# A change to a kernel

A Trainium2 kernel in raw Bass. Each change is traced through the code before it is run; then its result is given, and at the end why.

## The inputs

From the reference program:

~~~python
D_MODEL = 1024
BATCH = 1
SEQ = 512
DEPTH = 1
HEAD_DIM = 64
FOX_HEADS = 8
FOX_W = FOX_HEADS * HEAD_DIM
CONV_WIDTH = 512
CONV_K = 3
NSA_HEADS = 8
NSA_KV_GROUPS = 2
NSA_W = NSA_HEADS * HEAD_DIM
NSA_KV_W = NSA_KV_GROUPS * HEAD_DIM
CMP_LEN = 32
CMP_STRIDE = 16
SEL_LEN = 64
SEL_TOP = 16
WIN = 512
Q_BLOCK = 128
D_FF = 2816
FFN_CONV_K = 3
N_BRANCH = 3
EPS = 1e-6
NEG_INF = -1e30
FORCE_BONUS = 1e4
IN_SIZES = (D_MODEL, D_MODEL, D_MODEL,
            FOX_W, FOX_W, FOX_W, FOX_HEADS,
            CONV_WIDTH, CONV_WIDTH, CONV_WIDTH,
            NSA_W,
            NSA_KV_W, NSA_KV_W,
            NSA_KV_W, NSA_KV_W,
            NSA_KV_W, NSA_KV_W,
            NSA_HEADS * 3)
IN_DIM = sum(IN_SIZES)
FOX_F_OFFSET = 3 * D_MODEL + 3 * FOX_W
kernel_name = 'hybrid_fox_shortconv_nsa_block'
~~~

The reference program's inputs, by name, type and shape:

~~~text
x: float32 [1, 512, 1024]
norm_mix_g: float32 [1, 1024]
w_in: float32 [1, 1024, 7456]
b_in: float32 [1, 7456]
cmp_pe_k: float32 [1, 32, 64]
cmp_w1_k: float32 [1, 2048, 64]
cmp_w2_k: float32 [1, 64, 64]
cmp_pe_v: float32 [1, 32, 64]
cmp_w1_v: float32 [1, 2048, 64]
cmp_w2_v: float32 [1, 64, 64]
sc_conv_w: float32 [1, 3, 512]
w_br_a: float32 [1, 512, 1024]
w_br_b: float32 [1, 512, 1024]
w_br_c: float32 [1, 512, 1024]
w_o: float32 [1, 1024, 1024]
norm_ffn_g: float32 [1, 1024]
w_up: float32 [1, 1024, 5632]
ffn_conv_w: float32 [1, 3, 2816]
w_down: float32 [1, 2816, 1024]
norm_final_g: float32 [1024]
~~~

## The kernel

This version passes the check below. Parts that the changes do not touch are left out, as marked.

~~~python
import concourse.bass as bass
from concourse import mybir
from contextlib import ExitStack
D_MODEL = 1024
SEQ = 512
HEAD_DIM = 64
FOX_HEADS = 8
NSA_HEADS = 8
BR_W = 512
D_FF = 2816
CMP_LEN = 32
CMP_STRIDE = 16
EPS = 1e-6
NEG = -8e30
SCALE = HEAD_DIM ** -0.5
P128 = 128
KT = D_MODEL // P128
QT = SEQ // P128
FT = D_FF // P128
PAIRS = FOX_HEADS // 2
CH = KT * P128
O_GA, O_GB, O_GC = 0, D_MODEL, 2 * D_MODEL
O_FQ = 3 * D_MODEL
O_FK = O_FQ + BR_W
O_FV = O_FK + BR_W
O_FF = O_FV + BR_W
O_CB = O_FF + FOX_HEADS
O_CC = O_CB + BR_W
O_CX = O_CC + BR_W
O_NQ = O_CX + BR_W
O_KC = O_NQ + BR_W
O_VC, O_KS, O_VS, O_KW, O_VW = (O_KC + P128 * n for n in range(1, 6))
O_NG = O_VW + P128
C_GATE = 0
C_FQ, C_FK = 24, 28
C_CB, C_CC, C_CX = 32, 36, 40
# ... lines 37 to 66 left out
N_BLK = SEQ // CMP_STRIDE
CZ_W = 2 * N_BLK + 2
HALF_R = CMP_STRIDE // 2
P_LEN = [P128 * (i + 1) for i in range(QT)]
P_OFF = [0, 128, 384, 768]
P_ALL = sum(P_LEN)
T_LEN = [SEQ - P128 * j for j in range(QT)]
T_OFF = [0, 512, 1024, 896]
def hybrid_block(nc, x, norm_mix_g, w_in, b_in, cmp_pe_k, cmp_w1_k, cmp_w2_k, cmp_pe_v, cmp_w1_v,
                 cmp_w2_v, sc_conv_w, w_br_a, w_br_b, w_br_c, w_o, norm_ffn_g, w_up, ffn_conv_w,
                 w_down, norm_final_g, out):
    F = mybir.dt.float32
    R = mybir.dt.float32r
# ... lines 80 to 86 left out
    with ExitStack() as ctx:
        def sb(name, shape, dt=F, scope=ctx):
            return scope.enter_context(nc.sbuf_tensor(name, shape, dt))
        def sem(name):
            return ctx.enter_context(nc.semaphore(name))
# ... lines 92 to 119 left out
        br_hi = sb("br_hi", [P128, 2 * PAIRS, SEQ], R)
        br_lo = sb("br_lo", [P128, 2 * PAIRS, SEQ], R)
# ... lines 122 to 126 left out
        vn = sb("vn", [P128, 2, 2, QT, P128], R, att)
# ... lines 128 to 135 left out
        pt_lo = sb("pt_lo", [P128, 2, P_ALL], R, att)
        pt_hi = sb("pt_hi", [P128, 2, P_ALL], R, att)
# ... lines 138 to 153 left out
        vc = sb("vc", [P128, 2, P128], R, att)
        cz = sb("cz", [P128, 2, HALF_R, CZ_W], F, att)
        hid_s = sb("hid_s", [HEAD_DIM, 2, CZ_W], F, att)
        hid_t = sb("hid_t", [HEAD_DIM, 2, 2 * N_BLK], F, att)
        hid_b = sb("hid_b", [HEAD_DIM, 2], F, att)
        hid_k = sb("hid_k", [HEAD_DIM, 2 * N_BLK], F, att)
        alibi = sb("alibi", [P128, 2, SEQ], F, att)
        pad_att = sb("pad_att", [P128, 16], F, att)
        with ExitStack() as s:
# ... lines 163 to 176 left out
            w1 = sb("w1", [P128, 2, HALF_R, 2, HEAD_DIM], F, s)
            w2k = sb("w2k", [HEAD_DIM, 2, P128], F, s)
            w2v = sb("w2v", [HEAD_DIM, HEAD_DIM], F, s)
            hid_v = sb("hid_v", [HEAD_DIM, 2, 2, 2 * N_BLK], F, s)
        with ExitStack() as s:
            g_c = sb("g_c", [P128, KT, SEQ], F, s)
            mix = sb("mix", [P128, KT, SEQ], F, s)
            c_hi = sb("c_hi", [P128, PAIRS, SEQ], R, s)
            c_lo = sb("c_lo", [P128, PAIRS, SEQ], R, s)
            g_a = sb("g_a", [P128, SEQ], F, s)
            g_b = sb("g_b", [P128, SEQ], F, s)
            o_s = sb("o_s", [P128, SEQ], F, s)
            o_t = sb("o_t", [P128, SEQ], F, s)
# ... lines 190 to 207 left out
        S = [ctx.enter_context(nc.psum_tensor(f"s_bank{n}", [P128, SEQ], F)) for n in range(5)]
        O = ctx.enter_context(nc.psum_tensor("o_bank", [P128, SEQ], F))
        Z = [ctx.enter_context(nc.psum_tensor(f"z_bank{n}", [P128, SEQ], F)) for n in range(2)]
        banks = [*S, O, *Z]
# ... lines 212 to 238 left out
        v2_ready = sem("v2_ready"); v2_hi = sem("v2_hi"); v2_lo = sem("v2_lo")
# ... lines 240 to 249 left out
        pt_ready = sem("pt_ready")
        pt_hi_done = sem("pt_hi_done")
        pt_lo_done = sem("pt_lo_done")
        pv_s_done = sem("pv_s_done")
        pv_done = sem("pv_done")
        o_hi_done = sem("o_hi_done"); o_lo_done = sem("o_lo_done")
        o_saved = sem("o_saved"); o_sum = sem("o_sum"); o_mid = sem("o_mid")
        cz_ready = sem("cz_ready"); hid_done = sem("hid_done"); hid_ready = sem("hid_ready"); hid_sum = sem("hid_sum")
        gelu_done = sem("gelu_done")
        cmp_done = sem("cmp_done"); cmp_hi = sem("cmp_hi"); cmp_lo = sem("cmp_lo")
# ... lines 260 to 278 left out
        x_bank = [S[4], O, Z[0], S[3], S[0], S[1], S[2], Z[1]]
        v2_bank = x_bank[0:QT]
        def pt_part(tile, b):
            if b < 4:
                return tile[:, b // 2, SEQ * (b % 2):SEQ * (b % 2) + SEQ], S[b][:, :]
            return tile[:, :, 2 * SEQ:P_ALL], S[4][:, :].rearrange("p (a q) -> p a q", a=2)
# ... lines 285 to 288 left out
        def load_v2_part(queue, n, logits):
            k0, k1 = V2_K[n]
            to = raw[:, n % 2, 0:V2_W * (k1 - k0)].rearrange("p (k m) -> p k m", m=V2_W)
            if logits:
                cols, done = ((V2_V, O_FF, FOX_HEADS), (V2_V + FOX_HEADS, O_NG, 3 * NSA_HEADS)), lg_loaded[n]
            else:
                cols, done = ((0, O_VS, P128), (P128, O_VW, P128)), raw_loaded[n % 2]
            for c, o, m in cols:
                queue.dma_start(to[:, :, c:c + m], w_k[:, k0:k1, o:o + m]).then_inc(done, 16)
        @block.sync
        def _(sp):
# ... lines 300 to 309 left out
            def load_nq(n, slot, t):
                raw_free(n)
                for g in range(2):
                    sp.dma_start(view(slot, KT)[:, :, 64 * g:64 * g + 64],
                                 w_k[:, :, ds(O_NQ + 256 * g + HEAD_DIM * t, HEAD_DIM)]).then_inc(raw_loaded[slot], 16)
# ... lines 315 to 321 left out
            rows = [(0, 32, b_in[O_GA:O_FV]), (C_CB, 12, b_in[O_CB:O_NQ]),
# ... lines 323 to 330 left out
            for c, n, src in rows:
                sp.dma_start(rows1[c:c + n, :], src.rearrange("(r m) -> r m", m=P128)).then_inc(rows_loaded, 16)
            for g in range(2):
                sp.dma_start(rows1[C_NQ:C_NQ + PAIRS, 64 * g:64 * g + 64],
                             b_in[O_NQ + 256 * g:O_NQ + 256 * g + 256].rearrange("(r m) -> r m", m=HEAD_DIM)) \
                    .then_inc(rows_loaded, 16)
            sp.dma_start(rows1[C_PEK:C_PEK + CMP_LEN, 0:HEAD_DIM], cmp_pe_k[0]).then_inc(rows_loaded, 16)
            sp.dma_start(rows2[C_PEV:C_PEV + CMP_LEN, 0:HEAD_DIM], cmp_pe_v[0]).then_inc(rows_loaded, 16)
# ... lines 339 to 365 left out
            def fox_loads(i, last):
                n = N_FOX + 6 * i
                def load_w1(b):
                    for s in range(2):
                        for h in range(2):
                            sp.dma_start(w1[64 * s:64 * s + 64, b, ds(2 * i, 2), h, :],
                                         (cmp_w1_k, cmp_w1_v)[b][0].rearrange("(h s r d) m -> h s d r m", h=2, s=2, d=HEAD_DIM)
# ... lines 373 to 382 left out
                if last:
# ... lines 384 to 401 left out
            def load_yc(n, m):
                raw_free(n)
                for g in range(2):
                    sp.dma_start(view(n % 2, 4)[64 * g:64 * g + 64, :, :],
                                 w_br[2].rearrange("(g t d) n -> g d t n", g=2, d=HEAD_DIM)[g, :, :, P128 * m:P128 * (m + 2)]) \
# ... lines 407 to 462 left out
            for t in range(QT):
                for h, done in enumerate((y_low, y_high)):
                    sp.wait_ge(done, t + 1)
                    cols = slice(BR_W * h, BR_W * h + BR_W)
                    sp.dma_start(out_v[:, t, cols], y_out[:, t, cols]).then_inc(y_stored, 16)
            sp.wait_ge(y_stored, 32 * QT)
        @block.gpsimd
        def _(pool):
            def split_lo(slot, n, wide=CH):
                pool.wait_ge(hi_split, n + 1)
                pool.tensor_tensor(w_lo[:, slot, 0:wide], raw[:, slot, 0:wide], w_hi[:, slot, 0:wide].bitcast(F), ALU.subtract) \
                    .then_inc(lo_split, 1)
            pool.memset(rows1[:, HEAD_DIM:P128], 0.0).then_inc(rows_zero, 1)
            pool.memset(rows2[:, HEAD_DIM:P128], 0.0).then_inc(rows_zero, 1)
# ... lines 477 to 509 left out
            with pool.Fori(0, PAIRS) as i:
                n = N_FOX + 6 * i
                split_lo(0, n + 1)
                split_lo(1, n + 2)
                pool.wait_ge(masked, i + 1)
                pool.wait_ge(fbias_loaded, 16 * i + 16)
                for a in range(2):
                    pool.tensor_tensor(f_diag[:, a, :, :], f_bias[:, a, :].rearrange("p (t m) -> p t m", m=P128),
                                       tri[:, :].rearrange("p (o m) -> p o m", o=1).to_broadcast([P128, QT, P128]), ALU.add) \
                        .then_inc(diag_ready, 1)
                split_lo(0, n + 3)
                pool.wait_ge(vf_lo, QT)
# ... lines 522 to 528 stand in the diff
                split_lo(0, n + 5)
                split_lo(1, n + 6)
            assert N_NSA % 2 == 1 and N_END % 2 == 0
            for n in range(N_CMP + 1, N_NSA + 2):
                split_lo(n % 2, n)
            for a in range(2):
                pool.iota(alibi[:, a, :], [[1, SEQ]], base=P128 - SEQ, channel_multiplier=-1,
                          allow_small_or_imprecise_dtypes=True).then_inc(alibi_ready, 1)
            pool.wait_ge(alibi_ready, 2)
            pool.affine_select(out=alibi[:, :, :], in_=alibi[:, :, :], compare_op=ALU.is_ge, fill=64 * NEG,
                               base=SEQ - P128, pattern=[[0, 2], [-1, SEQ]], channel_multiplier=1).then_inc(alibi_ready, 1)
# ... lines 540 to 544 left out
            for m in range(KT):
                split_lo((N_WO + m + 2) % 2, N_WO + m + 2)
                if m:
                    pool.wait_ge(sq_done, m + 1)
                    pool.wait_ge(acc_done, m - 1)
                    pool.tensor_tensor(x_acc[:, :], x_acc[:, :], x_sq[:, m % 2, :], ALU.add).then_inc(acc_done, 1)
# ... lines 551 to 554 left out
            pool.tensor_tensor(last_lo[:, :], last_raw[:, :], last_hi[:, :].bitcast(F), ALU.subtract).then_inc(last_lo_done, 1)
            split_lo(1, N_END - 1)
        @block.tensor
        def _(pe):
            def mm3(out, w, r, first, last, onto=False):
                pe.matmul(out, w[0], r[0], start=first, stop=False, skip_group_check=onto)
                pe.matmul(out, w[0], r[1], start=False, stop=False, skip_group_check=onto)
                return pe.matmul(out, w[1], r[0], start=False, stop=last, skip_group_check=onto)
# ... lines 563 to 566 left out
            def project(slot, z, n, z_count, act=(h_hi, h_lo), ready=None):
                pe.wait_ge(z_free[z], z_count)
                pe.wait_ge(lo_split, n + 1)
                for k in range(KT):
                    if ready:
                        pe.wait_ge(ready, k + 1)
                    mm = mm3(Z[z][:, :], wt(slot, k), (act[0][:, k, :], act[1][:, k, :]), k == 0, k == KT - 1)
                mm.then_inc(tile_done, 1)
            def branch(slot, z, n, z_count, br, k0):
                pe.wait_ge(z_free[z], z_count)
                pe.wait_ge(lo_split, n + 1)
                for k in range(PAIRS):
                    mm = mm3(Z[z][:, :], wt(slot, k0 + k), (br_hi[:, br + k, :], br_lo[:, br + k, :]), k == 0, k == PAIRS - 1)
                mm.then_inc(tile_done, 1)
            def scores(kh, kl, pair, saved=None):
                def qk(tiles):
                    for part in range(3):
                        for a, i, place in tiles:
                            rows, toks = slice(64 * a, 64 * a + 64), slice(P128 * i, P128 * i + P128)
                            bank, col = place
                            mm = pe.matmul(banks[bank][:, col:col + P_LEN[i]], (q_hi, q_hi, q_lo)[part][rows, toks],
                                           (kh, kl, kh)[part][rows, 0:P_LEN[i]], start=(part == 0), stop=(part == 2))
                            if part == 2 and i != 2:
                                mm.then_inc(scored, 1)
# ... lines 591 to 599 left out
                else:
# ... lines 601 to 606 left out
                    pe.wait_ge(scored, 6 * pair + 3)
                    qk((t0[1], t1[0]))
            def transposes(pair):
                def pt(a, j, bank, col):
                    for i in range(j, QT):
                        mm = pe.transpose(S[bank][:, col + P128 * (i - j):col + P128 * (i - j + 1)],
                                          p_f[:, a, P_OFF[i] + P128 * j:P_OFF[i] + P128 * (j + 1)], ident[:, :])
                    return mm
                for a in range(2):
                    pe.wait_ge(normed, 2 * pair + a + 1)
                    pt(a, 0, 2 * a, 0).then_inc(pt_ready, 1)
                    pt(a, 1, 2 * a + 1, 0)
                    pt(a, 3, 2 * a + 1, T_LEN[1]).then_inc(pt_ready, 1)
# ... lines 620 to 632 stand in the diff
            def x_tile(k, t):
                return pe.transpose(x_bank[k][:, P128 * t:P128 * t + P128], x_n[:, t, P128 * k:P128 * k + P128], ident[:, :])
            pe.wait_ge(consts, 3)
            for t in range(QT - 1):
                pe.wait_ge(x_normed, t + 1)
                for k in range(KT - 1):
                    x_tile(k, t)
            pe.wait_ge(rows_loaded, 16 * 12)
            pe.transpose(Z[1][:, 0:N_COLS1], rows1[:, :], ident[0:N_COLS1, 0:N_COLS1])
            pe.transpose(Z[1][:, P128:P128 + N_COLS2], rows2[:, :], ident[0:N_COLS2, 0:N_COLS2]).then_inc(cols_t, 1)
            for k in range(KT - 1):
# ... lines 644 to 647 left out
            for t in range(QT):
                mm = x_tile(KT - 1, t)
            mm.then_inc(x_t, 1)
            for n, (k0, k1) in enumerate(V2_K):
                pe.wait_ge(lo_split, n + 1)
                for k in range(k0, k1):
# ... lines 654 to 657 left out
                    for t in range(QT):
                        if k == 0:
                            pe.wait_ge(h_lo_done, t + 1)
                        toks = slice(P128 * t, P128 * t + P128)
                        mm = mm3(v2_bank[t][:, 0:V2_W], (h_hi[:, k, toks], h_lo[:, k, toks]), w, k == 0, k == KT - 1)
                mm.then_inc(tile_done, 1)
            for n in range(N_V2, N_FOX):
                pe.wait_ge(lo_split, n + 1)
                for kk in range(2):
                    k = 2 * (n - N_V2) + kk
                    w = [p[:, n % 2, BR_W * kk:BR_W * kk + BR_W] for p in (w_hi, w_lo)]
                    for t in range(QT):
                        if k == 0 and t == QT - 1:
                            pe.wait_ge(v2_ready, 1)
                        toks = slice(P128 * t, P128 * t + P128)
                        mm = mm3(S[t][:, :], (h_hi[:, k, toks], h_lo[:, k, toks]), w, k == 0, k == KT - 1)
                mm.then_inc(tile_done, 1)
                if n == N_V2:
                    pe.wait_ge(lg_ready, QT)
                    for t in range(QT):
                        mm = pe.transpose(Z[1][0:32, P128 * t:P128 * t + P128], lg_t[:, t, :], ident[:, :])
                    mm.then_inc(fg_t, 1)
            project(1, 0, N_FOX, Z_FOX[0])
            with pe.Fori(0, PAIRS) as i:
# ... lines 682 to 687 left out
                pe.wait_ge(pt_lo_done, 5 * i + 1)
                pe.wait_ge(o_lo_done, i + 1)
# ... lines 690 to 700 left out
            for b in range(2):
                pe.wait_ge(cz_ready, 6 * b + 6)
                for r in range(HALF_R):
                    mm = pe.matmul(S[1 + b][:, 0:CZ_W], w1[:, b, r, :, :].rearrange("p h m -> p (h m)"), cz[:, b, r, :],
                                   start=(r == 0), stop=(r == HALF_R - 1))
                mm.then_inc(hid_done, 1)
            project(N_NSA % 2, 0, N_NSA, Z_NSA[0])
            pe.wait_ge(gelu_done, 1)
            for g in range(2):
                mm = pe.matmul(S[4][:, N_BLK * g:N_BLK * g + N_BLK], w2k[:, g, :], hid_k[:, N_BLK * g:N_BLK * g + N_BLK],
                               start=True, stop=True)
            mm.then_inc(cmp_done, 1)
            pe.wait_ge(gelu_done, 5)
            for g in range(2):
                mm = pe.matmul(O[:, 64 * g:64 * g + 64], hid_v[:, g, :, :].rearrange("p d c -> p (d c)"), w2v[:, :], start=True, stop=True)
            mm.then_inc(cmp_done, 1)
            def nsa_pair(i, first):
                n, z = N_NSA + 8 * i, 5 * i
                z0, z1 = Z_NSA[0] + z, Z_NSA[1] + z
                if not first:
# ... lines 721 to 723 left out
                pe.wait_ge(pt_lo_done, 5 * (PAIRS + 2 * i) + 1)
                pe.wait_ge(o_lo_done, PAIRS + i + 1)
                pe.wait_ge(cmp_lo, 3)
                scores(nk_hi[:, 2, :], nk_lo[:, 2, :], PAIRS + 2 * i)
                for t in range(QT):
                    toks = slice(P128 * t, P128 * t + P128)
                    to = (S[0], O)[t // 2][:, P_LEN[1] + P128 * (t % 2):P_LEN[1] + P128 * (t % 2) + P128]
                    pe.matmul(to, q_hi[:, toks], kc[:, :, :].rearrange("p s c -> p (s c)"), start=True, stop=False)
                    mm = pe.matmul(to[:, 0:2 * N_BLK], q_lo[:, toks], kc_hi, start=False, stop=True)
                mm.then_inc(c_scored, 1)
# ... lines 734 to 739 left out
                for t in range(QT):
                    mm = pe.transpose(O[:, P128 * t:P128 * t + P128], c_d[:, t, :, :].rearrange("p d c -> p (d c)"), ident[:, :])
                mm.then_inc(c_t, 1)
                project(1, 1, n + 4, z1 + 2)
                pe.wait_ge(c_t_lo, i + 1)
                for a, to in enumerate((O, S[0])):
                    pe.matmul(to[:, :], vc[:, a, :], c_pt[:, :], start=True, stop=False)
                product(vn[:, 0, :, :, :], PAIRS + 2 * i, (False, False), (False, True)).then_inc(pv_s_done, 1)
# ... lines 748 to 753 left out
                product(vn[:, 1, :, :, :], PAIRS + 2 * i + 1, (False, True), (True, True)).then_inc(pv_done, 1)
# ... lines 755 to 758 left out
            for kind, m in MIX_ORDER:
# ... lines 760 to 762 left out
                else:
                    pe.wait_ge(lo_split, n + 1)
                    for mt in range(2):
                        pe.wait_ge(z_free[tau % 2], Z_MIX[tau % 2] + tau // 2)
                        for k in range(PAIRS):
                            pe.wait_ge(o_lo_done, PAIRS + k + 1 + 1)
                            mm = mm3(Z[tau % 2][:, :], wt(n % 2, k, 4, P128 * mt), (c_hi[:, k, :], c_lo[:, k, :]),
                                     k == 0, k == PAIRS - 1)
                        mm.then_inc(tile_done, 1)
                        tau += 1
                n += 1
            for m in range(KT):
                project((N_WO + m) % 2, m % 2, N_WO + m, Z_WO[m % 2] + m // 2, (br_hi, br_lo),
# ... lines 776 to 778 left out
            pe.matmul(S[4][:, :], ones[:, :], x_acc[:, :], start=True, stop=True).then_inc(ss_done, 1)
# ... lines 780 to 783 left out
            def down(j, t, h, whi, wlo, first, last):
                toks, cols = slice(P128 * t, P128 * t + P128), slice(BR_W * h, BR_W * h + BR_W)
                return mm3(banks[2 * t + h][:, :], (act_hi[:, j, toks], act_lo[:, j, toks]), (whi[:, cols], wlo[:, cols]), first, last,
                           j >= FT // 2)
            for j in range(FT - 2):
# ... lines 789 to 791 left out
                for t in range(QT):
                    for h in range(2):
# ... lines 794 to 797 left out
                        mm = down(j, t, h, w_hi[:, n % 2, :], w_lo[:, n % 2, :], j == 0, j == FT // 2 - 1)
                        if j == FT // 2 - 1 and (t, h) != (QT - 1, 1):
                            mm.then_inc(down_half, 1)
                mm.then_inc(tile_done, 1)
# ... lines 802 to 810 left out
        def _(act):
            def split_hi(slot, n, tiles):
# ... lines 813 to 817 left out
                if tiles:
                    act.wait_ge(tile_done, tiles)
                act.activation(w_hi[:, slot, 0:wide], raw[:, slot, 0:wide], ACT.Copy).then_inc(hi_split, 1)
            def split_hi_in_loop(slot, loads, tiles):
                act.wait_ge(raw_loaded[slot], 32 * loads)
                act.wait_ge(tile_done, tiles)
                act.activation(w_hi[:, slot, :], raw[:, slot, :], ACT.Copy).then_inc(hi_split, 1)
            def evac_hi(dst, src, done, bias=0.0):
                act.activation(dst, src, ACT.Identity, bias=bias).then_inc(done, 1)
            def exponentials(pair, a):
                act.wait_ge(neg_ready, pair + 1)
# ... lines 829 to 831 left out
            def pt_high(pair):
                for b in range(5):
                    act.wait_ge(pt_ready, 5 * pair + b + 1)
                    dst, src = pt_part(pt_hi, b)
                    act.activation(dst, src, ACT.Copy).then_inc(pt_hi_done, 1)
# ... lines 837 to 845 left out
            split_hi(0, 0, 0)
            act.wait_ge(cols_ready, 2)
            for k in range(KT):
                act.wait_ge(x_t, k + 1)
                act.activation(h_hi[:, k, :], x_bank[k][:, :], ACT.Copy, scale=cols1[:, C_GMIX + k:C_GMIX + k + 1]).then_inc(h_hi_done, 1)
                if k == 4:
                    split_hi(1, 1, 0)
            split_hi(0, 2, 1)
            split_hi(1, 3, 2)
            split_hi(0, 4, 3)
            act.wait_ge(v2_ready, 3)
# ... lines 857 to 863 stand in the diff
            act.activation(lg_t[:, :, FOX_HEADS:], lg_t[:, :, FOX_HEADS:], ACT.Tanh, scale=0.5).then_inc(ng_tanh, 1)
            split_hi(1, 5, 4)
            act.wait_ge(fe_step, 1)
            act.activation(fe[:, :], fe[:, :], ACT.Exp).then_inc(fe_step, 1)
            act.wait_ge(fe_step, 2)
            act.activation(fe[:, :], fe[:, :], ACT.Ln, bias=1.0).then_inc(fe_step, 1)
            split_hi(0, 6, 5)
            split_hi(1, 7, 6)
            split_hi(0, 8, N_FOX)
            act.activation(act_cell[:, 5:6], eps_c[:, :], ACT.Exp)
            for t in range(QT):
                act.wait_ge(vf_ready, t + 1)
                act.activation(fv_hi[:, t, :], v_f[:, t, :], ACT.Copy).then_inc(vf_hi, 1)
            def gate_c(m, z, tiles):
                act.wait_ge(tile_done, tiles)
# ... lines 879 to 883 left out
            def fox_pair(i, last):
# ... lines 885 to 900 left out
                act.activation(conv_u[:, :], conv_t[:, 2:SEQ + 2], ACT.Copy, scale=cols1[:, ds(C_SC + 8 + i, 1)]).then_inc(conv_w2, 1)
                act.wait_ge(tile_done, T + 6)
                evac_hi(nk_hi[:, i, :], Z[1][:, :], nk_hi_done, cols1[:, ds(C_NK + i, 1)])
                split_hi_in_loop(0, L + 8, T + 6)
                act.wait_ge(conv_step, 3 * i + 3 + 1)
                act.activation(br_hi[:, PAIRS + i, :], conv_c[:, :], ACT.Copy).then_inc(conv_hi, 1)
                pt_high(i)
                if last:
                    act.wait_ge(vpad, 4 * PAIRS)
                    gate_c(4, 0, T_CMP + 1)
                    split_hi(N_NSA % 2, N_NSA, T_CMP + 1)
                else:
                    fox_q(i + 1)
# ... lines 914 to 920 stand in the diff
            fox_pair(PAIRS - 1, True)
            gate_c(5, 1, T_CMP + 2)
            split_hi((N_NSA + 1) % 2, N_NSA + 1, T_NSA)
            act.activation(act_cell[:, 1:2], eps_c[:, :], ACT.Gelu_apprx_tanh)
            for b, dst in enumerate(([(hid_k[:, :], slice(0, 2 * N_BLK))],
                                     [(hid_v[:, g, d, N_BLK * g:N_BLK * g + N_BLK], slice(N_BLK * g, N_BLK * g + N_BLK))
                                      for g in range(2) for d in range(2)])):
                act.wait_ge(hid_sum, 2 * b + 2)
                for d, cols in dst:
                    act.activation(d, hid_t[:, b, cols], ACT.Gelu_apprx_tanh, bias=hid_b[:, b:b + 1]).then_inc(gelu_done, 1)
            act.activation(act_cell[:, 2:3], eps_c[:, :], ACT.Exp)
            def nsa_q(i):
                T, L = T_NSA + 10 * i, 4 * i + N_NSA // 2
                act.wait_ge(tile_done, T + 1)
                evac_hi(q_hi[:, :], Z[0][:, :], q_hi_done, cols1[:, ds(C_NQ + i, 1)])
                split_hi_in_loop(1, L + 2, T + 1)
            nsa_q(0)
            act.wait_ge(cmp_done, 1)
            act.activation(kc_hi, S[4][:, 0:2 * N_BLK], ACT.Copy).then_inc(cmp_hi, 1)
# ... lines 940 to 946 stand in the diff
                if not first:
                    split_hi_in_loop(0, L + 2, T)
                    nsa_q(i)
                def tanh_gate(dst, z, col):
                    act.activation(dst, Z[z][:, :], ACT.Tanh, bias=half_b[:, col], scale=0.5).then_inc(z_free[z], 1)
                act.wait_ge(z_free[1], z1 - 1)
                act.wait_ge(tile_done, T + 2)
                tanh_gate(g_a[:, :], 1, ds(2 * i, 1))
                split_hi_in_loop(0, L + 3, T + 2)
                exponentials(PAIRS + 2 * i, 0)
                exponentials(PAIRS + 2 * i, 1)
# ... lines 958 to 966 left out
                act.activation(c_pt[:, :], O[:, :], ACT.Copy).then_inc(c_t_hi, 1)
# ... lines 968 to 972 left out
                act.activation(o_s[:, :], S[0][:, :], ACT.Copy).then_inc(o_saved, 1)
                exponentials(PAIRS + 2 * i + 1, 0)
                exponentials(PAIRS + 2 * i + 1, 1)
                act.wait_ge(gb_used, 2 * i + 1 + 1)
                act.wait_ge(tile_done, T + 7)
                tanh_gate(g_b[:, :], 0, ds(8 + 2 * i + 1, 1))
                split_hi_in_loop(0, L + 5, T + 7)
                split_hi_in_loop(1, L + 5, T + 9)
                pt_high(PAIRS + 2 * i + 1)
                act.wait_ge(tile_done, T + 10)
                tanh_gate(g_c[:, i, :], 1, ds(16 + i, 1))
# ... lines 984 to 990 stand in the diff
            def mix_high(m):
                act.wait_ge(mix_done, m + 1)
                act.activation(br_hi[:, m, :], mix[:, m, :], ACT.Copy, scale=0.5).then_inc(mix_hi, 1)
            n, tau = N_MIX, 0
            pending = []
            for kind, m in MIX_ORDER:
                split_hi((n + 1) % 2, n + 1, T_MIX + tau)
                for mt in pending:
                    mix_high(mt)
                pending = []
# ... lines 1001 to 1011 left out
            for m in range(KT):
                split_hi((N_WO + m) % 2, N_WO + m + 2, T_WO + m + 1)
                act.wait_ge(z_free[m % 2], Z_WO[m % 2] + m // 2 + 1)
                act.activation(h_hi[:, m, :], x2[:, m, :], ACT.Copy, scale=cols1[:, C_GFFN + m:C_GFFN + m + 1]).then_inc(xg_hi, 1)
# ... lines 1016 to 1019 left out
            act.activation(rstd[:, :], S[4][:, :], ACT.Sqrt, bias=eps_c[:, :], scale=1.0 / D_MODEL).then_inc(rs_sqrt, 1)
            split_hi(N_UP % 2, N_UP + 2, T_UP + 1)
            act.activation(act_cell[:, 3:4], eps_c[:, :], ACT.Silu)
            def up_pair(i):
# ... lines 1024 to 1028 left out
                act.activation(u_c[:, :], u_t[:, 2:SEQ + 2], ACT.Copy, scale=cols2[:, ds(C_FFN + 2 * FT + i, 1)]).then_inc(u_w2, 1)
# ... lines 1030 to 1036 left out
                act.activation(act_hi[:, i, :], u_c[:, :], ACT.Copy).then_inc(act_hi_done, 1)
# ... lines 1038 to 1045 left out
            act.activation(last_hi[:, :], last_raw[:, :], ACT.Copy).then_inc(last_hi_done, 1)
# ... lines 1047 to 1055 left out
            def scale_low(t):
                act.wait_ge(y_gained, t + 1)
                act.wait_ge(y_rs, t + 1)
                act.activation(y_out[:, t, 0:BR_W], y_out[:, t, 0:BR_W], ACT.Copy, scale=stat[:, 3, t:t + 1]).then_inc(y_low, 1)
# ... lines 1060 to 1067 left out
        def _(dve):
            def sub_lo(dst, src, bias, hi, done):
                dve.scalar_tensor_tensor(dst, src, bias, hi.bitcast(F), ALU.add, ALU.subtract).then_inc(done, 1)
            def pt_low(pair):
                for b in range(5):
                    dve.wait_ge(pt_hi_done, 5 * pair + b + 1)
                    if b == 0:
                        dve.wait_ge(pt_ready, 5 * pair + 5)
                    dst, src = pt_part(pt_lo, b)
                    hi, _ = pt_part(pt_hi, b)
                    dve.tensor_tensor(dst, src, hi.bitcast(F), ALU.subtract).then_inc(pt_lo_done, 1)
# ... lines 1079 to 1082 left out
            def mask_tile(a, i, k0, k1, bias, top, at=score_at):
                bank, col, _ = at[a, i]
                return dve.tensor_tensor_reduce(p_f[:, a, P_OFF[i] + k0:P_OFF[i] + k1], banks[bank][:, col + k0:col + k1],
                                                bias, SCALE, -3e38, ALU.add, ALU.max, top)
            def wait_scores(pair, a, i, at=score_at):
                n = at[a, i][2]
                if (a, i) in ((0, 3), (0, 2), (1, 3), (1, 2), (0, 1)):
                    dve.wait_ge(scored, 6 * pair + n)
                    dve.memset(wait_cell[:, n - 1:n], 0.0)
            def invert(pair, a):
                dve.wait_ge(exp_done, 8 * pair + 4 * a + 4)
# ... lines 1094 to 1099 left out
            for done in (pt_lo_done, o_lo_done, masked, conv_step, conv_lo, gb_used, act_lo_done, u_step):
                dve.sem_inc(done, 1)
            dve.memset(eps_c[:, :], EPS).then_inc(eps_ready, 1)
            for t in range(QT):
# ... lines 1104 to 1107 left out
                for p in range(parts):
                    cols = slice(D_MODEL // parts * p, D_MODEL // parts * (p + 1))
                    dve.tensor_scalar(x_n[:, t, cols], x_in[:, t, cols], stat[:, 3, t:t + 1], None, ALU.mult).then_inc(x_normed, 1)
# ... lines 1111 to 1113 left out
            for k in range(KT):
                dve.wait_ge(h_hi_done, k + 1)
                dve.scalar_tensor_tensor(h_lo[:, k, :], x_bank[k][:, :], cols1[:, C_GMIX + k:C_GMIX + k + 1],
                                         h_hi[:, k, :].bitcast(F), ALU.mult, ALU.subtract).then_inc(h_lo_done, 1)
            dve.wait_ge(cols_ready, 1)
            dve.tensor_scalar(half_b[:, :], cols1[:, C_GATE:C_GATE + 24], 0.5, None, ALU.mult)
            dve.wait_ge(small_loaded, 16 * 5)
            dve.wait_ge(tile_done, N_V2)
            for t in (3, 0, 1, 2):
                dve.tensor_tensor(lg_t[:, t, :], v2_bank[t][:, V2_V:V2_W], vb[:, BR_W + V2_V:BR_W + V2_W], ALU.add).then_inc(lg_ready, 1)
                dve.tensor_tensor(v2_f[:, t, :, :].rearrange("p b d -> p (b d)"), v2_bank[t][:, 0:V2_V], vb[:, BR_W:BR_W + V2_V], ALU.add) \
                    .then_inc(z_free[0] if t == 2 else v2_ready, 1)
            dve.wait_ge(z_free[1], 1)
            dve.scalar_tensor_tensor(fe[:, :], fg[:, :], -1.0, fg[:, :], ALU.mult, ALU.min).then_inc(fe_step, 1)
            dve.wait_ge(v2_ready, 3)
# ... lines 1129 to 1137 stand in the diff
            dve.wait_ge(fe_step, 3)
            dve.scalar_tensor_tensor(fe[:, :], fg[:, :], 0.0, fe[:, :], ALU.min, ALU.subtract).then_inc(fe_step, 1)
            dve.wait_ge(consts, 5)
            dve.wait_ge(fe_step, 4)
            dve.tensor_tensor_scan(fe[:, :], f_one[:, :], fe[:, :], 0.0, ALU.mult, ALU.add).then_inc(fe_step, 1)
            dve.wait_ge(fe_step, 5)
            dve.tensor_scalar(fe[:, :], fe[:, :], -1.0 / SCALE, None, ALU.mult).then_inc(fe_step, 1)
            dve.wait_ge(tile_done, N_FOX)
            for t in range(QT):
                dve.tensor_tensor(v_f[:, t, :], S[t][:, :], vb[:, 0:BR_W], ALU.add).then_inc(vf_ready, 1)
            for t in range(QT):
                dve.wait_ge(vf_hi, t + 1)
                dve.tensor_tensor(fv_lo[:, t, :], v_f[:, t, :], fv_hi[:, t, :].bitcast(F), ALU.subtract).then_inc(vf_lo, 1)
# ... lines 1151 to 1153 left out
            def fox_pair(i, last):
# ... lines 1155 to 1176 left out
                dve.scalar_tensor_tensor(conv_t[:, 2:SEQ + 2], Z[0][:, :], cols1[:, ds(C_CX + i, 1)], conv_c[:, :],
                                         ALU.add, ALU.mult).then_inc(z_free[0], 1)
# ... lines 1179 to 1181 left out
                for tap in (1, 0):
                    dve.scalar_tensor_tensor(conv_u[:, :], conv_t[:, tap:SEQ + tap], cols1[:, ds(C_SC + 4 * tap + i, 1)], conv_u[:, :],
                                             ALU.mult, ALU.add).then_inc(conv_step, 1)
                    dve.wait_ge(conv_step, 3 * i + 2 - tap + 1)
                dve.tensor_tensor(conv_c[:, :], conv_u[:, :], conv_b[:, :], ALU.mult).then_inc(conv_step, 1)
                dve.wait_ge(nk_hi_done, i + 1)
                sub_lo(nk_lo[:, i, :], Z[1][:, :], cols1[:, ds(C_NK + i, 1)], nk_hi[:, i, :], z_free[1])
                dve.wait_ge(conv_hi, i + 1)
                dve.tensor_tensor(br_lo[:, PAIRS + i, :], conv_c[:, :], br_hi[:, PAIRS + i, :].bitcast(F), ALU.subtract).then_inc(conv_lo, 1)
                pt_low(i)
                if not last:
                    fox_q_lo(i + 1)
                else:
# ... lines 1195 to 1207 stand in the diff
                    to = slice(64 * s, 64 * s + 64)
                    for g in range(2):
                        rows = slice(64 * g, 64 * g + 64)
                        hi, lo = (t[rows, b, :].bitcast(F).rearrange("p (c s r) -> p s r c", s=2, r=HALF_R)[:, s, :, :] for t in (nk_hi, nk_lo))
                        dve.tensor_tensor(cz[to, b, :, N_BLK * g:N_BLK * g + N_BLK], hi, lo, ALU.add).then_inc(cz_ready, 1)
                    dve.tensor_copy(cz[to, b, :, 2 * N_BLK:CZ_W],
                                    pe_cols[0:64, pe_col:pe_col + CMP_LEN].rearrange("p (h s r) -> p s r h", h=2, s=2)[:, s, :, :]) \
                        .then_inc(cz_ready, 1)
            fox_q_lo(0)
            with dve.Fori(0, PAIRS - 1) as i:
                fox_pair(i, False)
            fox_pair(PAIRS - 1, True)
            dve.wait_ge(alibi_ready, 3)
            for a in range(2):
                dve.tensor_scalar(alibi[:, a, :], alibi[:, a, :], 0.5 ** (1 + 4 * a) / SCALE, None, ALU.mult).then_inc(alibi_scaled, 1)
            for b in range(2):
                dve.wait_ge(hid_done, b + 1)
                dve.tensor_copy(hid_s[:, b, :], S[1 + b][64:P128, 0:CZ_W]).then_inc(hid_ready, 1)
            for b in range(2):
                dve.wait_ge(hid_ready, b + 1)
                dve.tensor_tensor(hid_t[:, b, :], S[1 + b][0:64, 0:2 * N_BLK], hid_s[:, b, 1:2 * N_BLK + 1], ALU.add).then_inc(hid_sum, 1)
                dve.tensor_tensor(hid_b[:, b:b + 1], S[1 + b][0:64, 2 * N_BLK:2 * N_BLK + 1], hid_s[:, b, 2 * N_BLK + 1:CZ_W], ALU.add).then_inc(hid_sum, 1)
# ... lines 1230 to 1238 stand in the diff
                z0, z1 = Z_NSA[0] + 5 * i, Z_NSA[1] + 5 * i
                def softmax_scores(pair, at):
                    for a, t in at:
                        if at is score_at and (a, t) == (0, 1):
                            dve.wait_ge(c_scored, i + 1)
                            dve.memset(wait_cell[:, 4:5], 0.0)
                        wait_scores(pair, a, t, at)
                        op = mask_tile(a, t, 0, P_LEN[t], alibi[:, a, SEQ - P_LEN[t]:SEQ], mx[:, a, t:t + 1], at)
                    op.then_inc(masked, 1)
                    dve.wait_ge(masked, pair + 1 + 1)
                    dve.tensor_scalar(neg_mx[:, :, :], mx[:, :, :], -1.0, None, ALU.mult).then_inc(neg_ready, 1)
                def gated_norm(pair, br):
                    for a in range(2):
                        invert(pair, a)
                        dve.wait_ge(inv_ready, 4 * pair - 2 * PAIRS + 2 * a + 1)
                        g = gates[:, br, 4 * a:4 * a + 4, :][:, ds(i, 1), :].rearrange("p h t -> p (h t)")
                        dve.tensor_tensor(p_inv[:, a, :], p_inv[:, a, :], g, ALU.mult).then_inc(inv_ready, 1)
                        dve.wait_ge(inv_ready, 4 * pair - 2 * PAIRS + 2 * a + 2)
# ... lines 1257 to 1263 left out
                c_o = [bank[:, P_LEN[1]:SEQ].rearrange("p (t s c) -> p s t c", s=2, c=2 * N_BLK) for bank in (S[0], O)]
                cp_t, cb_t = (c[:, :, :, :].rearrange("p t a c -> p t (a c)") for c in (c_p, c_bias))
                for h in range(2):
                    dve.scalar_tensor_tensor(cp_t[:, 2 * h:2 * h + 2, :], c_o[h][:, 1, :, :], SCALE, cb_t[:, 2 * h:2 * h + 2, :],
                                             ALU.mult, ALU.add).then_inc(c_half, 1)
                for h in range(2):
                    dve.wait_ge(c_half, 2 * i + h + 1)
                    op = dve.scalar_tensor_tensor(cp_t[:, 2 * h:2 * h + 2, :], c_o[h][:, 0, :, :], SCALE, cp_t[:, 2 * h:2 * h + 2, :],
                                                  ALU.mult, ALU.add)
# ... lines 1273 to 1276 left out
                dve.tensor_tensor(cp, cp, c_mx[:, :, :].rearrange("p t (a o) -> p (t a) o", o=1).to_broadcast([P128, 2 * QT, CMP_LEN]),
                                  ALU.subtract).then_inc(c_step, 1)
                gated_norm(PAIRS + 2 * i, 1)
                dve.wait_ge(c_exp, i + 1)
                dve.tensor_reduce(c_sum[:, :, :].rearrange("p t a -> p (t a)"), cp, AX.X, ALU.add).then_inc(c_red, 1)
# ... lines 1282 to 1293 left out
                def gated(m, t, z_a, z_b):
                    dve.wait_ge(z_free[1], z_a)
                    dve.wait_ge(tile_done, t + 1)
                    dve.scalar_tensor_tensor(mix[:, m, :], g_a[:, :], 1.0, Z[1][:, :], ALU.add, ALU.mult).then_inc(z_free[1], 1)
                    dve.wait_ge(z_free[0], z_b)
                    dve.wait_ge(tile_done, t + 2)
                    dve.scalar_tensor_tensor(g_b[:, :], g_b[:, :], 1.0, Z[0][:, :], ALU.add, ALU.mult).then_inc(z_free[0], 1)
                    dve.wait_ge(z_free[1], z_a + 1)
                    dve.wait_ge(z_free[0], z_b + 1)
                    dve.tensor_tensor(mix[:, m, :], mix[:, m, :], g_b[:, :], ALU.add).then_inc(gb_used, 1)
# ... lines 1304 to 1306 left out
                low = slice(64, P128)
                dve.tensor_tensor(c_pt[low, :], O[low, :], c_pt[low, :].bitcast(F), ALU.subtract).then_inc(c_t_lo, 1)
                dve.wait_ge(pv_s_done, i + 1)
                softmax_scores(PAIRS + 2 * i + 1, score_at_local)
                dve.wait_ge(masked, PAIRS + 2 * i + 2 + 1)
                dve.tensor_scalar(alibi[:, :, :], alibi[:, :, :], 0.5, None, ALU.mult).then_inc(c_step, 1)
                dve.tensor_scalar(c_bias[:, :, :, :], c_bias[:, :, :, :], 0.5, None, ALU.mult).then_inc(c_step, 1)
                dve.wait_ge(c_step, 5 * i + 5)
                gated_norm(PAIRS + 2 * i + 1, 2)
                gated(2 * i + 1, T + 7, z1 + 3, z0 + 4)
                pt_low(PAIRS + 2 * i + 1)
# ... lines 1318 to 1334 stand in the diff
                    tau += 1
                    continue
                for mt in (m, m + 1):
                    z = tau % 2
                    dve.wait_ge(z_free[z], Z_MIX[z] + tau // 2)
                    dve.wait_ge(tile_done, T_MIX + tau + 1)
                    g = g_c[:, mt, :]
                    dve.scalar_tensor_tensor(g, g, 1.0, Z[z][:, :], ALU.add, ALU.mult).then_inc(z_free[z], 1)
                    dve.wait_ge(z_free[z], Z_MIX[z] + tau // 2 + 1)
                    dve.tensor_tensor(mix[:, mt, :], mix[:, mt, :], g, ALU.add).then_inc(mix_done, 1)
                    tau += 1
                for mt in (m, m + 1):
                    dve.wait_ge(mix_hi, mt + 1)
                    dve.scalar_tensor_tensor(br_lo[:, mt, :], mix[:, mt, :], 0.5, br_hi[:, mt, :].bitcast(F),
                                             ALU.mult, ALU.subtract).then_inc(mix_lo, 1)
            for m in range(KT):
# ... lines 1351 to 1356 left out
                dve.tensor_tensor(x2[:, m, :], Z[z][:, :], x2[:, m, :], ALU.add).then_inc(z_free[z], 1)
                dve.wait_ge(z_free[z], Z_WO[z] + m // 2 + 1)
                dve.wait_ge(xg_hi, m + 1)
                dve.scalar_tensor_tensor(h_lo[:, m, :], x2[:, m, :], cols1[:, C_GFFN + m:C_GFFN + m + 1], h_hi[:, m, :].bitcast(F),
                                         ALU.mult, ALU.subtract).then_inc(xg_lo, 1)
# ... lines 1362 to 1367 left out
            with dve.Fori(0, FT) as i:
# ... lines 1369 to 1375 left out
                for tap in (1, 0):
                    dve.scalar_tensor_tensor(u_c[:, :], u_t[:, tap:SEQ + tap], cols2[:, ds(C_FFN + FT * tap + i, 1)], u_c[:, :],
                                             ALU.mult, ALU.add).then_inc(u_step, 1)
# ... lines 1379 to 1385 left out
                dve.tensor_tensor(act_lo[:, i, :], u_c[:, :], act_hi[:, i, :].bitcast(F), ALU.subtract).then_inc(act_lo_done, 1)
            def add_residual(t, h):
                cols = slice(BR_W * h, BR_W * h + BR_W)
# ... lines 1389 to 1392 left out
                dve.tensor_tensor(banks[2 * t + h][:, :], banks[2 * t + h][:, :], x2_t[:, t, cols], ALU.add).then_inc(y_added, 1)
            def gain_low(t):
                dve.wait_ge(y_sqd, 2 * t + 1)
                dve.tensor_scalar(stat[:, 2, t:t + 1], stat[:, 0, t:t + 1], 1.0 / D_MODEL, EPS, ALU.mult, ALU.add).then_inc(y_ms, 1)
# ... lines 1397 to 1431 left out
~~~

## The check

Each version is built for the chip and then run in the instruction-level simulator with its race detector on. The run must end, and the outputs must be finite and agree with the reference within bounds. A version can fail by a data race, a semaphore race, a deadlock, NaN or inf, wrong values, a read of memory that it has not written, or a refusal by the build. The simulator fills memory that was never written with NaN and refuses most reads of bytes that still belong to an earlier tile.

## Change 1, to the kernel above

~~~diff
--- before.py
+++ after.py
@@ -522,7 +522,7 @@
                 pool.wait_ge(pv_done, i + 1)
                 for lo, src in enumerate((fv_hi, fv_lo)):
                     for a in range(2):
-                        c = 64 * (a ^ lo)
+                        c = 64 * lo
                         pool.tensor_copy(vp[:, a, :, c:c + 64],
                                          src[:, :, ds(P128 * i + 64 * a, 64)].bitcast(F)).then_inc(vpad, 1)
                 split_lo(1, n + 4)
@@ -620,13 +620,18 @@
                 pt(0, 2, 4, 0)
                 pt(1, 2, 4, T_LEN[2]).then_inc(pt_ready, 1)
             def product(v, pair, first, last):
-                for b, tiles in enumerate((((0, 0),), ((0, 1), (0, 3)), ((1, 0),), ((1, 1), (1, 3)), ((0, 2), (1, 2)))):
-                    pe.wait_ge(pt_lo_done, 5 * pair + b + 1 + 1)
+                for b, tiles in enumerate((((0, 0),), ((0, 1),), ((1, 0),), ((1, 1),), ((0, 2), (1, 2), (0, 3), (1, 3)))):
+                    pe.wait_ge(pt_hi_done, 5 * pair + b + 1)
                     for a, j in tiles:
                         o = T_OFF[j]
-                        to = (O, S[0])[a][:, P128 * j:SEQ]
-                        pe.matmul(to, v[:, a, j, :], pt_hi[:, a, o:o + T_LEN[j]], start=first[a] and j == 0, stop=False)
-                        mm = pe.matmul(to, v[:, a, j, :], pt_lo[:, a, o:o + T_LEN[j]], start=False, stop=last[a] and j == 2)
+                        pe.matmul((O, S[0])[a][:, P128 * j:SEQ], v[:, a, j, :], pt_hi[:, a, o:o + T_LEN[j]],
+                                  start=first[a] and j == 0, stop=False)
+                pe.wait_ge(pt_lo_done, 5 * pair + 5 + 1)
+                for j in (3, 2, 1, 0):
+                    for a in range(2):
+                        o = T_OFF[j]
+                        mm = pe.matmul((O, S[0])[a][0:HEAD_DIM, P128 * j:SEQ], v[:, a, j, 0:HEAD_DIM], pt_lo[:, a, o:o + T_LEN[j]],
+                                       start=False, stop=last[a] and j == 0)
                 return mm
             for done in (pv_done, c_t):
                 pe.sem_inc(done, 1)
@@ -857,7 +862,7 @@
             act.wait_ge(z_free[0], 1)
             act.wait_ge(consts, N_CONST)
             for a in range(2):
-                act.activation(vn[:, :, a, :, 64 * a:64 * a + 64],
+                act.activation(vn[:, :, a, :, 0:64],
                                v2_f[:, :, :, 64 * a:64 * a + 64].rearrange("p t b d -> p b t d"), ACT.Copy).then_inc(v2_hi, 1)
             act.wait_ge(fg_t, 1)
             act.activation(fg[:, :], Z[1][0:FOX_HEADS, :], ACT.Copy).then_inc(z_free[1], 1)
@@ -914,7 +919,7 @@
                 act.wait_ge(pv_done, i + 1 + 1)
                 for a, acc in enumerate((O, S[0])):
                     rows = slice(64 * a, 64 * a + 64)
-                    act.activation(br_hi[rows, i, :], acc[rows, :], ACT.Copy).then_inc(o_hi_done, 1)
+                    act.activation(br_hi[rows, i, :], acc[0:64, :], ACT.Copy).then_inc(o_hi_done, 1)
             fox_q(0)
             with act.Fori(0, PAIRS - 1) as i:
                 fox_pair(i, False)
@@ -940,7 +945,7 @@
             act.wait_ge(cmp_done, 2)
             for a in range(2):
                 cols = slice(64 * a, 64 * a + 64)
-                act.activation(vc[:, a, cols], O[:, cols], ACT.Copy).then_inc(cmp_hi, 1)
+                act.activation(vc[:, a, 0:64], O[:, cols], ACT.Copy).then_inc(cmp_hi, 1)
             def nsa_pair(i, first):
                 T, L = T_NSA + 10 * i, 4 * i + N_NSA // 2
                 z0, z1 = Z_NSA[0] + 5 * i, Z_NSA[1] + 5 * i
@@ -984,7 +989,7 @@
                 act.wait_ge(pv_done, PAIRS + i + 1 + 1)
                 act.activation(c_hi[0:64, i, :], O[0:64, :], ACT.Copy).then_inc(o_hi_done, 1)
                 act.wait_ge(o_sum, 2 * i + 1)
-                act.activation(c_hi[64:P128, i, :], o_s[64:P128, :], ACT.Copy).then_inc(o_hi_done, 1)
+                act.activation(c_hi[64:P128, i, :], o_t[64:P128, :], ACT.Copy).then_inc(o_hi_done, 1)
             nsa_pair(0, True)
             with act.Fori(1, PAIRS) as i:
                 nsa_pair(i, False)
@@ -1129,9 +1134,9 @@
             dve.wait_ge(z_free[0], 1)
             for a in range(2):
                 dve.wait_ge(v2_hi, a + 1)
-                dve.tensor_tensor(vn[:, :, a, :, 64 - 64 * a:P128 - 64 * a],
+                dve.tensor_tensor(vn[:, :, a, :, 64:P128],
                                   v2_f[:, :, :, 64 * a:64 * a + 64].rearrange("p t b d -> p b t d"),
-                                  vn[:, :, a, :, 64 * a:64 * a + 64].bitcast(F), ALU.subtract).then_inc(v2_lo, 1)
+                                  vn[:, :, a, :, 0:64].bitcast(F), ALU.subtract).then_inc(v2_lo, 1)
             dve.wait_ge(ng_tanh, 1)
             dve.tensor_scalar(gates[:, :, :, :], lg_t[:, :, FOX_HEADS:].rearrange("p t (h b) -> p b h t", b=3),
                               0.5, 0.5, ALU.mult, ALU.add).then_inc(gates_ready, 1)
@@ -1195,13 +1200,13 @@
                     dve.wait_ge(z_free[1], Z_CMP[1])
                     group_rows(0, C_PEK, cols1)
                     group_rows(1, C_PEV, cols2)
-                halves = ((O, slice(0, 64), slice(64, P128)), (S[0], slice(64, P128), slice(0, 64)))
-                for a, (acc, rows, others) in enumerate(halves):
+                halves = ((O, slice(0, 64)), (S[0], slice(64, P128)))
+                for a, (acc, rows) in enumerate(halves):
                     dve.wait_ge(o_hi_done, 2 * i + a + 1)
-                    dve.tensor_tensor(br_lo[rows, i, :], acc[rows, :], br_hi[rows, i, :].bitcast(F), ALU.subtract).then_inc(o_mid, 1)
-                for a, (acc, rows, others) in enumerate(halves):
+                    dve.tensor_tensor(br_lo[rows, i, :], acc[0:64, :], br_hi[rows, i, :].bitcast(F), ALU.subtract).then_inc(o_mid, 1)
+                for a, (acc, rows) in enumerate(halves):
                     dve.wait_ge(o_mid, 2 * i + a + 1)
-                    op = dve.tensor_tensor(br_lo[rows, i, :], acc[others, :], br_lo[rows, i, :].bitcast(F), ALU.add)
+                    op = dve.tensor_tensor(br_lo[rows, i, :], acc[64:P128, :], br_lo[rows, i, :].bitcast(F), ALU.add)
                 op.then_inc(o_lo_done, 1)
             def group_rows(b, pe_col, pe_cols):
                 for s in range(2):
@@ -1230,9 +1235,9 @@
             dve.wait_ge(cmp_hi, 1)
             dve.tensor_tensor(kc_lo, S[4][:, 0:2 * N_BLK], kc_hi.bitcast(F), ALU.subtract).then_inc(cmp_lo, 1)
             for a in range(2):
-                cols, others = slice(64 * a, 64 * a + 64), slice(64 - 64 * a, P128 - 64 * a)
+                cols = slice(64 * a, 64 * a + 64)
                 dve.wait_ge(cmp_hi, 3)
-                dve.tensor_tensor(vc[:, a, others], O[:, cols], vc[:, a, cols].bitcast(F), ALU.subtract).then_inc(cmp_lo, 1)
+                dve.tensor_tensor(vc[:, a, 64:P128], O[:, cols], vc[:, a, 0:64].bitcast(F), ALU.subtract).then_inc(cmp_lo, 1)
             dve.wait_ge(alibi_scaled, 2)
             with dve.Fori(0, PAIRS) as i:
                 T = T_NSA + 10 * i
@@ -1318,17 +1323,17 @@
                 top, low = slice(0, 64), slice(64, P128)
                 dve.wait_ge(pv_done, PAIRS + i + 1 + 1)
                 dve.wait_ge(o_saved, i + 1)
+                dve.tensor_tensor(o_t[low, :], S[0][top, :], o_s[top, :], ALU.add).then_inc(o_sum, 1)
                 dve.tensor_tensor(o_s[low, :], S[0][low, :], o_s[low, :], ALU.add).then_inc(o_sum, 1)
-                dve.tensor_tensor(o_t[low, :], S[0][top, :], o_s[top, :], ALU.add).then_inc(o_sum, 1)
                 dve.wait_ge(o_hi_done, 2 * PAIRS + 2 * i + 1)
                 dve.tensor_tensor(c_lo[top, i, :], O[top, :], c_hi[top, i, :].bitcast(F), ALU.subtract).then_inc(o_mid, 1)
                 dve.wait_ge(o_hi_done, 2 * PAIRS + 2 * i + 2)
-                dve.tensor_tensor(c_lo[low, i, :], o_s[low, :], c_hi[low, i, :].bitcast(F), ALU.subtract).then_inc(o_mid, 1)
+                dve.tensor_tensor(c_lo[low, i, :], o_t[low, :], c_hi[low, i, :].bitcast(F), ALU.subtract).then_inc(o_mid, 1)
                 dve.wait_ge(o_mid, 2 * PAIRS + 2 * i + 1)
                 dve.tensor_tensor(c_lo[top, i, :], O[low, :], c_lo[top, i, :].bitcast(F), ALU.add)
                 dve.wait_ge(o_mid, 2 * PAIRS + 2 * i + 2)
                 dve.wait_ge(o_sum, 2 * i + 2)
-                dve.tensor_tensor(c_lo[low, i, :], o_t[low, :], c_lo[low, i, :].bitcast(F), ALU.add).then_inc(o_lo_done, 1)
+                dve.tensor_tensor(c_lo[low, i, :], o_s[low, :], c_lo[low, i, :].bitcast(F), ALU.add).then_inc(o_lo_done, 1)
             tau = 0
             for kind, m in MIX_ORDER:
                 if kind == "gc":
~~~

### Trace

1. The hunks in order.
 - Pool `vp`: the column base becomes `c = 64 * lo` for both heads.
 - PE `product`: it waits on `pt_hi_done` instead of `pt_lo_done`, tile (a,3) moves to part 4, and the `pt_lo` matmuls become a second pass over output rows 0:64. Banks O and S[0].
 - ACT `vn`: high halves go to columns 0:64 for both heads.
 - ACT `br_hi`: both heads read `acc[0:64, :]`.
 - ACT `vc`: high halves go to columns 0:64.
 - ACT `c_hi`: the lower half reads `o_t` instead of `o_s`.
 - DVE `vn`: low halves go to columns 64:128.
 - DVE `br_lo`: both heads use bank rows 0:64, then 64:128.
 - DVE `vc`: low halves go to columns 64:128.
 - DVE `c_lo`: `o_t` is summed first, and the roles of `o_t` and `o_s` swap.

2. `vp` coverage. For lo=0 (`fv_hi`), c=0 for a=0 and a=1; for lo=1 (`fv_lo`), c=64 for both. Each head's 128 columns are written by two copies, and `vpad` still rises by 4 a trip (1 to 4 on trip 0, 13 to 16 on trip 3). No column stays unwritten.

3. `vn` and `vc` coverage. ACT writes `vn[:, :, a, :, 0:64]` and increments `v2_hi`; DVE waits `v2_hi` a+1, reads the same columns and writes 64:128. For `vc`, DVE waits `cmp_hi` 3, so both ACT copies are complete, and reads `vc[:, a, 0:64]`. All 128 columns have a writer.

4. Arithmetic of `product`. With high values in columns 0:64, a full matmul against `pt_hi` puts high×high in rows 0:64 and high×low in rows 64:128. The second pass uses `v[:, a, j, 0:HEAD_DIM]` with `pt_lo` and adds into rows 0:64. The two row halves sum to the wanted three terms; only low×low is dropped, a second-order term. For j=0 the right side is 512 columns, for j=3 it is 896:1024 and lands at columns 384:512. Those fit one bank.

5. Tile arrival of the high parts. `pt_part` gives part 0 as a=0 columns 0:512 (j=0), part 1 as a=0 columns 512:1024 (j=1 and j=3), parts 2 and 3 as the same for a=1, and part 4 as columns 1024:1280 (j=2). The new list takes (a,3) in part 4, later than its data. Every `pt_hi` read follows its `pt_hi_done`.

6. Accumulation flags. For Fox, O starts at part 0 and S[0] at part 2, j=0, over 512 columns and 128 rows, so the later matmuls accumulate. The Trainium skill says a first-matmul flag clears bits over the bank and the quadrants written, so the 64-row pass clears nothing. The `stop` flag now covers only rows 0:64; the earlier code's stop covered only columns 256:512. The skill says that flag has no observable effect on hardware; how the builder treats the uncovered rows is not printed.

7. What else lives in S[0]? `transposes` issues `pt(a, 0, 2 * a, 0)`, so for a=0, j=0 the bank is S[0]: 512 columns of transposed probabilities. Part 0 of `pt_part` returns `S[b]` = S[0] as the source. ACT reads it in `pt_high`, and DVE reads it again in `pt_low`: `dve.tensor_tensor(dst, src, hi.bitcast(F), ALU.subtract).then_inc(pt_lo_done, 1)`. Then `product` writes S[0] for a=1. Question: does anything hold the PE write until both reads are over?

8. Before the change. At b=2 the PE waited `pt_lo_done` ≥ 5·pair+4. With the initial `sem_inc` of 1, that means three `pt_low` parts complete for this pair, part 0's read of S[0] among them. For pair 0 the value is 4, and for Fox pair 3 it is 19. The removed wait protected the bank.

9. After the change. At b=2 the PE waits `pt_hi_done` ≥ 5·pair+3: 3 for pair 0, 8 for pair 1, 18 for pair 3. ACT raises it after copying parts 0, 1 and 2; `pt_high` waits only on `pt_ready`. So ACT's read of S[0] is ordered, but ACT has no wait on DVE here. DVE's part 0 waits `pt_hi_done` 5·pair+1 and `pt_ready` 5·pair+5, then reads S[0]. The wait on `pt_lo_done` 5·pair+6 comes only after the whole first pass, including `start=True` into S[0]. The DVE read and that matmul are siblings with no edge between them.

10. Could another path supply the edge? In Fox, `pool.wait_ge(pv_done, i + 1)` and the `vpad` copies depend on the previous product, not on this pair's `pt_low`. `pe.wait_ge(pt_lo_done, 5 * i + 1)` at the top concerns the preceding pair. DVE runs `pt_low(i)` after its `z_free[1]` and `conv_lo` increments, so those cannot signal the read. Lines 690-700, with the Fox call, are not printed.

11. NSA. The first product has `pe.wait_ge(c_t_lo, i + 1)` before S[0] is started; the DVE lines between that increment and `pt_low` are partly absent, so this one may be covered. The second product, `product(vn[:, 1, ...], PAIRS + 2 * i + 1, (False, True), (True, True))`, starts S[0] again at part 2. DVE calls `pt_low(PAIRS + 2 * i + 1)` right after `gated(...)`, and the next printed DVE step waits `pv_done`. No printed increment lies after the S[0] read and before that product except `pt_lo_done` itself. Lines 748-753 are not printed.

12. The timing is close too: DVE part 0 waits until all five transposes are ready and may trail ACT, and if it trails, it reads the new product in place of transposed probabilities. The Trainium skill also calls a TensorE write beside a VectorE read of one bank and quadrant a collision.

13. Output side. `br_hi[64:128]` reads S[0] rows 0:64 after `pv_done`; `br_lo` subtracts from the same rows, then adds rows 64:128 after `o_mid`. Each DVE op has one PSUM and one SBUF input. For NSA, `o_t[low]` is now the first `o_sum` increment, 2i+1, which is what ACT awaits before reading `o_t`; the final add waits 2i+2 for `o_s[low]`. These agree.

14. Weighing: layouts and counts agree. The S[0] overwrite at part 2, unordered against the DVE read of part 0, appears in the Fox product and the second NSA product and is met first in Fox pair 0. An unseen wait is the only remaining escape. The forecast is a data race.

Verdict before the run: it fails with a data race (chance of passing: 8 in 100).

### Result

The version failed with a data race.

~~~text
PsumBankConflict: PSUM bank conflict (core 0): PE WRITE(s_bank0) and the earlier DVE READ(s_bank0) both use PSUM bank 0, partitions 0-31, and nothing orders them: the earlier instruction is DVE instruction #99 and engine PE is only synchronized with DVE instructions through #96.
Prior Instruction I-4663 : DVE TensorTensor wait:S[pt_ready]>=R[DVE_tmp_4660] out=[dt.float32r@pt_lo_set:[[2560, 128], [1, 512]]] in=[dt.float32@s_bank0_set:[[512, 128], [1, 512]], dt.float32@pt_hi_set:[[2560, 128], [1, 512]]] op=AluOpType.subtract  update:S[pt_lo_done]++1
Current Instruction I-1481 :  PE Matmult wait:S[pt_hi_done]>=R[PE_tmp_1478] out=[dt.float32@s_bank0_set:[[512, 128], [1, 512]]] in=[dt.float32r@pt_hi_set+1280:[[2560, 128], [1, 512]], dt.float32r@vp_set+512:[[1024, 128], [1, 128]]] start_tensor_calc=True stop_tensor_calc=False tile_size=(128, 128) tile_position=(0, 0) 
~~~

## Trying a fix

Step 9 found it: PE Matmult I-1481 starts `s_bank0` after `pt_hi_done` alone, while DVE I-4663 (#99) still reads it for `pt_lo` part 0. PE knows DVE through #96. Before part 2, `product` needs part 0's `pt_lo_done` count, 5·pair+2 with the initial increment.

~~~diff
--- before.py
+++ after.py
@@ -623,4 +623,6 @@
                 for b, tiles in enumerate((((0, 0),), ((0, 1),), ((1, 0),), ((1, 1),), ((0, 2), (1, 2), (0, 3), (1, 3)))):
                     pe.wait_ge(pt_hi_done, 5 * pair + b + 1)
+                    if b == 2:
+                        pe.wait_ge(pt_lo_done, 5 * pair + 1 + 1)
                     for a, j in tiles:
                         o = T_OFF[j]
~~~

The added wait orders the first S[0] matmul after DVE's part 0 read, in Fox and both NSA products. Parts 1 to 4 read S[1] to S[4], which `product` does not write. DVE part 0 needs only the transposes and the first high copy, both issued before this wait, so no cycle arises. The remaining risk is the stop flag, which reaches only rows 0:64, and the left-out lines. Chance of passing: 84 in 100.

The patched version stopped with an error in the simulator.

~~~text
RuntimeError: Attempt to read from psum tensor o_bank but that data is in the middle of an accumulation group. 
~~~

### A second try, on top of the first

The race no longer shows; it hid a second fault of change 1. The message names a read of `o_bank` inside an open accumulation group, and no row numbers. The first pass of `product` opens and fills all 128 output rows with `stop=False`. The only stop now sits in the second pass, on `[0:HEAD_DIM, ...]`, so rows 64:128 are never closed, and DVE reads `acc[64:P128, :]` for `br_lo`. The kernel before the change stopped over all 128 rows at j=2; its columns 256:512 sufficed, so the missing extent is the rows. The last matmul must therefore span both halves, for S[0] as for O. Widening only j=0 covers every row and column of the bank without reopening or skipping a group check. Tiles 3, 2 and 1 stay narrow.

~~~diff
--- before.py
+++ after.py
@@ -631,7 +631,8 @@
                 pe.wait_ge(pt_lo_done, 5 * pair + 5 + 1)
                 for j in (3, 2, 1, 0):
+                    m = HEAD_DIM if j else P128
                     for a in range(2):
                         o = T_OFF[j]
-                        mm = pe.matmul((O, S[0])[a][0:HEAD_DIM, P128 * j:SEQ], v[:, a, j, 0:HEAD_DIM], pt_lo[:, a, o:o + T_LEN[j]],
+                        mm = pe.matmul((O, S[0])[a][0:m, P128 * j:SEQ], v[:, a, j, 0:m], pt_lo[:, a, o:o + T_LEN[j]],
                                        start=False, stop=last[a] and j == 0)
                 return mm
~~~

The stopping matmul now covers 128 rows and 512 columns of each bank, so later reads of either half should find the group closed. Rows 64:128 gain the low×low term for j=0, which belongs to the exact product and is second order. `vp`, `vn` and the banks have all 128 columns or rows written. No semaphore count changes. The remaining risk is a further fault behind this one in the NSA part, which may not have run yet. Chance of passing: 85 in 100.

The patched version passed the check.

The run confirms both patches together in the simulator, not on a chip, and tests no other hunk alone. The added wait cures the race, holding the first S[0] matmul of part 2 behind DVE's part 0 subtract. The first try claims too much for the first NSA product: there the `vc` matmul starts S[0] before `product` is called, behind `c_t_lo`, so the added wait does not guard that start. Its order against DVE's read rests on left-out lines; the passing run reported no conflict there. The full-width j=0 matmul closes the group over both row halves. Given up are the overlap of part 2 onward with that subtract and the narrow low pass for j=0, a quarter of its tiles.

## Why change 1 failed

A matmul may overwrite a PSUM bank only when it is ordered, by whatever chain of waits, after every reader of the old data, not merely after the engine that made its operand. The code and the first message supply that rule; the old `pt_lo_done` wait at part 2 guarded S[0] as well as `pt_lo`. On a chip, not run, a late DVE read takes product values for probabilities, and the Trainium skill on PSUM says a TensorE write beside a VectorE read in one bank and quadrant raises an error and returns wrong data.

The second run, with the passing one, gives another rule: every partition that a group has left open must have that group stopped there before it is read. Columns were not the trouble: the stop at j=0 already spanned all 512, while its rows ended at 64. This is the simulator's bookkeeping; by the skill, cited in step 6, the stop flag itself has no observable effect on hardware. The second patch therefore satisfies the simulator's check and cures nothing that a chip would meet; the wait of the first patch does.

The trace in hindsight. Steps 7 to 9 decided the race, and their counts 5·pair+4 and 5·pair+3 recount correctly. Step 6 saw that the stop covered only rows 0:64 and left it open; the second run shows that this was a fault, so the first clause of step 14, "layouts and counts agree", passed over it.

Step 13 is too broad: "Each DVE op has one PSUM and one SBUF input" holds for the `br_lo` ops. The NSA ops on `c_lo[low, i, :]` read `o_t` with `c_hi`, and `o_s` with `c_lo`: two SBUF inputs each.

The first result settles the doubt of step 10: for Fox, the left-out lines 690-700 hold no saving wait. Step 11 rested on left-out lines, and its second NSA conflict stays likely, not shown by a run; the patched version's shared `product` waits on `pt_lo_done` there also.

To carry over. When a change moves a matmul's wait from the later to the earlier of two readers' semaphores, check whether the matmul's output bank is still a source of the later reader; the dropped wait may have guarded that bank as well as the operand. When a change narrows a group's last matmul, check that its stop still covers the partitions read afterwards.
